# A change to a kernel

A Trainium2 kernel in raw Bass. Each change is traced through the code before it is run; then its result is given, and at the end why.

## The inputs

From the reference program:

~~~python
D_MODEL = 1024
BATCH = 1
SEQ = 1024
DEPTH = 2
GRID_W = 64
CTX_LEN = 256
HEAD_DIM = 64
ROPE_THETA = 10000.0
EPS = 1e-6
Q_BLOCK = 128
NEG_INF = -1e30
ATTN_SCALE = HEAD_DIM ** -0.5
A_HEADS = 8
A_KV_HEADS = 2
B_HEADS = 8
B_KV_HEADS = 2
B_WINDOW = 128
C_WIDTH = 512
C_CONV = 31
D_HEADS = 8
NA_KH = 8
NA_KW = 16
A_Q = A_HEADS * HEAD_DIM
A_KV = A_KV_HEADS * HEAD_DIM
B_Q = B_HEADS * HEAD_DIM
B_KV = B_KV_HEADS * HEAD_DIM
D_W = D_HEADS * HEAD_DIM
EVEN_WIDTHS = (A_Q, A_KV, A_KV, A_Q, B_Q, B_KV, B_KV, B_Q)
ODD_WIDTHS = (C_WIDTH, C_WIDTH, C_WIDTH, D_W, D_W, D_W, D_W)
EVEN_IN = sum(EVEN_WIDTHS)
ODD_IN = sum(ODD_WIDTHS)
EVEN_MIX = A_Q + B_Q
ODD_MIX = C_WIDTH + D_W
DEPTH_2 = 1
CHUNK = 64
N_MIXERS = 4
GLA_HEADS = 4
GLA_DK = (D_MODEL // 2) // GLA_HEADS
GLA_DV = D_MODEL // GLA_HEADS
GLA_GATE_RANK = 16
GLA_TAU = 16.0
GLA_IN = 2 * GLA_HEADS * GLA_DK + 2 * GLA_HEADS * GLA_DV + GLA_GATE_RANK
POOL_WINDOWS = (2, 4, 8, 16)
POOL_GROUPS = len(POOL_WINDOWS)
def setup_inputs(seed=0):
    out = dict(first_inputs(seed))
    for name, value in second_inputs(seed + 1).items():
        if name != "x":
            out[name + "_2"] = value
    return out
def setup_inputs(seed=0):
    import zlib
    import numpy as np
    out = dict(_drawn_inputs(seed))
    spreads = {}
    factors = {'mod_b': 3.976,
     'norm_g': 5.072,
     'a_q_gain': 8.0,
     'a_k_gain': 8.0,
     'b_sink': 8.0,
     'c_dw_b': 8.0,
     'c_ln_g': 7.54,
     'c_ln_b': 8.0,
     'd_rpb': 8.0,
     'ffn_norm_w_2': 4.266,
     'final_norm_w_2': 2.838,
     'gla_norm_w_2': 4.95,
     'ffn_conv_b_2': 4.321}
    for name, (base, spread) in spreads.items():
        noise = np.random.default_rng([zlib.crc32(name.encode()), seed]).standard_normal(out[name].shape)
        drawn = base * np.exp(spread * noise) if base else spread * noise
        out[name] = __import__('jax').numpy.asarray(drawn.astype(out[name].dtype))
    for name, factor in factors.items():
        out[name] = (out[name] * factor).astype(out[name].dtype)
    return out
~~~

## The kernel

This version passes the check below. Parts that the changes do not touch are left out, as marked.

~~~python
from contextlib import ExitStack
import concourse.bass as bass
from concourse import mybir
from concourse.alu_op_type import AluOpType as ALU
ACT = mybir.ActivationFunctionType
F32 = mybir.dt.float32
AX_X = mybir.AxisListType.X
P = 128
LAT, CTX, D = 1024, 256, 1024
TOK = LAT + CTX
KT = D // P
BANK = 512
SLOT = 3 * BANK
HEADS, DH, QT = 8, 64, LAT // P
EPS = 1e-6
WSLOTS = 4
UP_T, DOWN_K = 44, 22
# ... lines 18 to 20 left out
GRID = 64
D_LOCAL = 10 * GRID
D_BASE = [min(max(2 * j - 4, 0), 6) for j in range(QT)]
# ... lines 24 to 27 left out
GBASE, NW = {}, 0
for _n, _c in STREAM:
    GBASE[_n] = NW
# ... lines 31 to 38 left out
RPB_ROWS, RPB_PAD = 20, 64
def RPB_AT(h, e):
    return RPB_PAD + (h * RPB_ROWS + e) * 31 + 15
def product_tiles():
    out = [("n0", "nrm", 0), ("mod0", "mod", 0)]
    for ph in ("evA", "evB"):
# ... lines 45 to 52 left out
    out += [("evO", "res", m) for m in range(KT)]
    out += [("n1", "nrm", 0)]
# ... lines 55 to 61 left out
    out += [("odO", "res", m) for m in range(KT)]
    out += [("n2", "nrm", 0), ("n3", "nrm", 0)]
    out += [("gla", "k", m) for m in range(4)] + [("gla", "glr", 0)]
    for m in range(4):
        out += [("gla", "z", m)] + [("gla", "v", 4 * m + i) for i in range(4)]
# ... lines 67 to 73 stand in the diff
TILES = product_tiles()
TINDEX = {key: t for t, key in enumerate(TILES)}
def group_plan(sizes):
# ... lines 77 to 80 left out
    for n, (g, j) in enumerate(items):
        steps[n]["F"] = n
        at = max(at + 1, first[g + 1] + 3)
        steps[at]["B"] = n
# ... lines 85 to 100 left out
def program(nc, wall, wdown, wglr, wgate2, vec, xl_in, xc_in, consts, ropes, bmask, dmask, rpb, out):
    with ExitStack() as ctx:
        def sb(name, shape):
            return ctx.enter_context(nc.sbuf_tensor(name, shape, F32))
        def sem(name):
            return ctx.enter_context(nc.semaphore(name))
        XL = sb("x_lat", [P, KT, LAT])
        XC = sb("x_ctx", [P, KT * CTX])
        XCv = XC[:, :].rearrange("p (k n) -> p k n", k=KT)
# ... lines 110 to 114 left out
        MA = sb("mod_scale", [P, 2, KT, 2])
# ... lines 116 to 122 left out
        expanded = nc.dram_tensor("expanded_bias", (HEADS, RPB_ROWS, GRID, GRID), F32, kind="Internal").ap()
        ps = ctx.enter_context(nc.psum_tensor("ps", [P, 8 * BANK], F32))
        def area(off, *shape):
            n = 1
            for x in shape:
                n *= x
            assert off + n <= ARENA, (off, n)
            v = A[:, off:off + n]
            if len(shape) == 2:
                v = v.rearrange("p (a b) -> p a b", a=shape[0])
            return v
        def vcol(name, i=0, n=1):
            return V[:, VOFF[name] + i:VOFF[name] + i + n]
        W = area(0, WSLOTS, KT * P).rearrange("p s (k m) -> p s k m", k=KT)
# ... lines 137 to 152 left out
        HG = area(4096, KT, LAT)
# ... lines 154 to 163 left out
        SQ_B = XC[:, LAT:2 * LAT]
        def gla_o(h):
            return OUTS[:, h - 1] if h else OUT0
        R_PS, KV_PS, O_PS, SSQ_PS = 0, 2 * BANK, 4 * BANK, 6 * BANK
        BLK, NBLK = 4, GH * NCH // 4
        ACTV = area(12288, DOWN_K, LAT)
# ... lines 170 to 175 stand in the diff
        GSMALL_Wv = GSMALL_W.rearrange("p (k m) -> p k m", k=KT)
        def NSQ(ph, k):
            return {"n0": SQ, "n1": SQ, "n2": area(14336, 2, LAT), "n3": area(22648, 2, LAT),
                    "n4": area(12288, 2, LAT), "n5": area(4096, 2, LAT)}[ph][:, k % 2, :]
        def NRS(ph):
            return {"n0": RS, "n1": RS, "n2": area(12288, LAT), "n3": area(17408, LAT), "n4": area(14336, LAT),
# ... lines 182 to 187 stand in the diff
        w_mod = sem("mod_weights_used")
        late_in = [sem(f"late_mod_weights_in{i}") for i in range(3)]
        late_t = sem("late_mod_rows_summed")
        late_d = sem("late_mod_dve_step")
        ps_ready = sem("product_ready")
        ps_free = [sem(f"product_slot{i}_free") for i in range(2)]
# ... lines 194 to 197 left out
        x_in = [sem(f"residual_pair{i}_in") for i in range(KT // 2)]
        rope_in = sem("rope_in")
        table_in = sem("bias_table_expanded")
        small_in = sem("gla_small_in")
        bmask_in = sem("band_mask_in")
# ... lines 203 to 214 stand in the diff
        ms_ready = sem("mean_square_ready")
        sd_ready = sem("root_ready")
# ... lines 217 to 222 left out
        h_ready = sem("h_ready")
# ... lines 224 to 248 left out
        gm_ready = sem("gla_mix_ready")
# ... lines 250 to 256 left out
        gn_rs = sem("gla_head_reciprocal_quarters_ready")
        fa_ready = sem("ffn_conv_started")
# ... lines 259 to 264 stand in the diff
            t = TINDEX[(ph, kind, i)]
            return t, slot(t)
        NORM_CTX = ("n0", "n1")
        X_BASE = {"n1": 0, "n2": 8, "n4": 16, "n5": 24}
        G_BASE = {"cg": 10, "od_end": 26, "gla_end": 50}
        H_READY_OUT = 32
        RS_STEP = {"n1": 1, "n2": 2, "n4": 3, "n5": 4}
        SQU_BASE, b = {}, 0
        for name, n in [("n0", 7), ("n1", 6), ("ln", 3), ("n2", 6), ("n4", 6), ("n5", 6)]:
# ... lines 274 to 276 left out
        sq_order = [("n0", 8), ("evA", 5), ("n1", 8), ("ln", 4), ("n2", 8), ("n4", 8), ("n5", 8)]
# ... lines 278 to 290 left out
        XC_LOW, XC_HIGH = XC[:, 0:1024], XC[:, 1024:2048]
# ... lines 292 to 299 left out
        S_T, NM_BC, PV_O, MISC = 0, 4 * BANK, 6 * BANK, 7 * BANK
        lat_ctx = [(q, False) for q in range(QT)] + [(q, True) for q in range(2)]
        soft = {}
        for name, groups, ring, g_rows in (("A", [group_a(*x) for x in lat_ctx], LOW + HIGH, 0),
                                           ("B", [group_b(*x) for x in lat_ctx], LOW, 4)):
            items, first, plan = group_plan([len(gr["keys"]) for gr in groups])
            at = {"groups": groups, "items": items, "first": first, "plan": plan, "ring": ring[:-2], "sums": [XC_HIGH, ring[-1]],
# ... lines 307 to 313 stand in the diff
            at["misc"] = []
            for st in plan:
# ... lines 316 to 328 left out
        def misc_free(at, use):
            i = at["misc"].index(use)
            if i == 0:
                return None
            kind, g, h = at["misc"][i - 1]
# ... lines 334 to 340 stand in the diff
        D_TB = [4 * BANK, 5 * BANK]
        d_scores = sem("grid_scores_ready")
# ... lines 343 to 347 left out
        d_o_out = sem("grid_values_gated")
        d_recip = sem("grid_reciprocals_ready")
# ... lines 350 to 356 stand in the diff
        def d_chunk_tiles(c):
            return list(range(4 * c, min(4 * c + 4, 14)))
        TB, OB = 6 * BANK, 7 * BANK
        MROW = area(14336, MOD0 * P)[0:2, :]
        def mod_rows(m, n=1):
            q, r = divmod(m, 4)
            b = (TB if q == 3 else tile("mod0", "mod")[1] + q * BANK) + r * P
            return ps[0:2, b:b + n * P]
        def ring_of(g):
            i = g - GBASE["evO"]
            return g if i < 0 else g - 24 if i >= 32 else GBASE["evO"] + i // 4
        def in_ring_at(r):
            i = r - GBASE["evO"]
            return r if i < 0 else r + 24 if i >= 8 else GBASE["evO"] + 4 * i
# ... lines 371 to 378 left out
        def weights_done(g):
# ... lines 380 to 383 left out
            if ph == "evO":
                return ps_ready, TINDEX[(ph, "res", i // 4)] + 1
            if ph == "evB" and i >= 6:
                m, r = divmod(i - 6, 3)
                return (ps_ready, TINDEX[(ph, "gate", m)] + 1) if r == 0 else (late_t, 2 * m + r)
            if ph in ("evA", "evB"):
                key = (ph, "qk", i) if i < 5 else (ph, "v", TOK // P - 1) if i == 5 else (ph, "gate", i - 6)
            elif ph == "od":
                key = ((ph, "cgl" if i % 2 == 0 else "cv", i // 2) if i < 8 else (ph, "v", TOK // P - 1) if i < 12 else
                       (ph, ("cg", "dq", "dk", "dg")[(i - 12) // 4], i % 4))
            elif ph == "gla" and i >= 16:
                return r_ready, i - 15
            elif ph == "gla":
# ... lines 397 to 403 stand in the diff
        block = ctx.enter_context(nc.Block())
        @block.sync
        def _(sp):
            for dst, src in ((V[:, :], vec), (CST[:, :], consts)):
                sp.dma_start(dst, src).then_inc(first_loads, 16)
            def load_weight(g):
                r = ring_of(g)
                if r >= WSLOTS:
                    s, v = weights_done(in_ring_at(r - WSLOTS))
                    sp.wait_ge(s, v)
                sp.dma_start(A[:, (r % WSLOTS) * 1024:(r % WSLOTS + 1) * 1024], wall[g]).then_inc(w_in[r % WSLOTS], 16)
            for k in range(0, KT, 2):
                sp.dma_start(XL[:, k:k + 2, :], xl_in[:, k:k + 2, :]).then_inc(x_in[k // 2], 16)
                sp.dma_start(XCv[:, k:k + 2, :], xc_in[:, k:k + 2, :]).then_inc(x_in[k // 2], 16)
            for g in range(NW):
                if g == MOD0:
                    sp.dma_start(ROPE, ropes).then_inc(rope_in, 16)
                if g == GBASE["evO"]:
                    sp.wait_ge(qk_done, 10)
                    sp.dma_start(MASK_PREV, bmask[:, 256:384]).then_inc(bmask_in, 16)
                    sp.dma_start(MASK_NEXT, bmask[:, 0:128]).then_inc(bmask_in, 16)
                    for m in range(WSLOTS):
                        load_weight(g + 4 * m)
# ... lines 427 to 434 stand in the diff
                            sp.dma_start(late_weights(8 + i)[0], wall[g + 4 * m + 1 + i % 3].rearrange("p (k m) -> p k m", k=KT))\
                              .then_inc(late_in[i % 3], 16)
                        if 1 <= m <= WSLOTS:
                            load_weight(g + 4 * (m + 3))
                if g == GBASE["od"] + WSLOTS:
                    sp.wait_ge(hn, 2 * KT)
                    for k in range(0, KT, 2):
                        sp.dma_start(x_store[:, k:k + 2, :], XL[:, k:k + 2, :]).then_inc(x_saved, 16)
                if g == GBASE["odO"] + WSLOTS:
# ... lines 444 to 461 stand in the diff
            sp.wait_ge(outs, 16 * KT)
        @block.gpsimd
        def _(pool):
            pool.wait_ge(w_mod, MOD0)
            src = bass.AP(rpb.tensor, RPB_AT(0, 0), [[31, HEADS * RPB_ROWS], [-1, GRID], [1, GRID]])
            pool.dma_start(expanded.rearrange("h r q k -> (h r) q k"), src).then_inc(table_in, 16)
            def prob_sums(at):
                for n, (g, j) in enumerate(at["items"]):
# ... lines 470 to 474 left out
                    if j == 1:
                        if g >= 2:
                            pool.wait_ge(at["den"], g - 1)
# ... lines 478 to 481 left out
                    pool.tensor_tensor(total, one, ring[n % len(ring)], ALU.add).then_inc(at["pooled"], 1)
            prob_sums(soft["A"])
            prob_sums(soft["B"])
            pool.wait_ge(soft["B"]["mixed"], 10)
            pool.memset(U[:, :, 0:PAD], 0.0).then_inc(u_zero, 1)
            pool.memset(U[:, :, PAD + LAT:LAT + 2 * PAD], 0.0).then_inc(u_zero, 1)
            def bias(cls):
# ... lines 489 to 495 left out
                if cls == 0:
                    pool.wait_ge(table_in, 16)
                    pool.wait_ge(ps_ready, TINDEX[("od", "dg", 3)] + 1)
                def rows(q):
                    for h in (2 * q, 2 * q + 1):
                        for half in range(2):
                            e = D_BASE[qt] - 2 * qt - half + 7 + 2
                            dst = BT[64 * half:64 * half + 64, s, h * D_LOCAL:(h + 1) * D_LOCAL].rearrange("p (r c) -> p r c", r=10)
                            src = expanded[h, e:e + 10].rearrange("r q k -> q r k")
                            pool.dma_start(dst, src).then_inc(bias_in[s][q], 16)
                rows(0)
                pool.wait_ge(dmask_in[s], 16 * (cls // 2 + 1))
                for q in range(4):
# ... lines 509 to 511 left out
                    for h in (2 * q, 2 * q + 1):
                        dst = BT[:, s, h * D_LOCAL:(h + 1) * D_LOCAL]
                        pool.tensor_tensor(dst, dst, masks, ALU.add).then_inc(bias_ready, 1)
            pool.wait_ge(mix_ready, 4)
            for cls in range(5):
                bias(cls)
            pool.wait_ge(ps_ready, TINDEX[("odO", "res", KT - 1)] + 1)
            pool.memset(SMASK, 1.0).then_inc(pool_done, 1)
            pool.wait_ge(pool_done, 1)
            pool.memset(SMASK.rearrange("p (c s) -> p c s", s=CHUNK)[:, :, 0:1], 0.0).then_inc(pool_done, 1)
# ... lines 522 to 527 stand in the diff
                if t >= 2:
                    pe.wait_ge(ps_free[t % 2], t // 2)
            def wait_weight(g):
                pe.wait_ge(w_in[ring_of(g) % WSLOTS], 16 * (ring_of(g) // WSLOTS + 1))
            def product(key, g, rhs, chunks, k_ready=None):
                t, o = tile(*key)
                wait_weight(g)
                wait_slot(t)
                for k in range(KT):
                    if k_ready:
                        pe.wait_ge(*k_ready(k))
                    for c, n in chunks:
                        mm = pe.matmul(ps[:, o + c:o + c + n], W[:, ring_of(g) % WSLOTS, k, :], rhs(k, c, n),
                                       start=(k == 0), stop=(k == KT - 1))
                mm.then_inc(ps_ready, 1)
            full = ((0, 512), (512, 512), (LAT, CTX))
            lat = ((0, 512), (512, 512))
            def hrow(k, c, n):
                return H[:, k, c:c + n]
            def first_norm_sums():
# ... lines 548 to 552 left out
                mm.then_inc(ps_ready, 1)
# ... lines 554 to 565 left out
                t, o = tile(ph, "nrm")
# ... lines 567 to 610 left out
            def even_half(ph, first):
                g0 = GBASE[ph]
# ... lines 613 to 638 left out
            def grid_attention(t_next):
                for s in range(2):
                    pe.wait_ge(ps_free[s], (t_next + 1 - s) // 2)
                def scores(u):
                    qt, j = divmod(u, HEADS // 2)
                    b0 = D_BASE[qt] * GRID
# ... lines 645 to 706 left out
            def soft_attention(at, t_next):
# ... lines 708 to 734 left out
                for st, ahead in zip(at["plan"], at["plan"][1:] + [{}]):
# ... lines 736 to 749 left out
                    if "PV" in st:
# ... lines 751 to 757 left out
                        for kv in range(2):
                            for half in range(2):
# ... lines 760 to 762 left out
                                mm = pe.matmul(ps[r, o:o + 256], VE[:, kt, 64 * kv:64 * kv + 64], heads,
                                               start=(j == 0 and kv == 0), stop=(j == len(groups[g]["keys"]) - 1),
                                               skip_group_check=True)
# ... lines 766 to 798 left out
            g0 = GBASE["od"]
# ... lines 800 to 845 left out
            def hg(k, c, n):
                return HG[:, k, c:c + n]
            g0 = GBASE["gla"]
# ... lines 849 to 936 left out
            def gla_out(m, k):
                t, o = tile("glaO", "res", m)
# ... lines 939 to 941 left out
                if k == KT - 1:
                    mm.then_inc(ps_ready, 1)
            wait_weight(g1)
            for k in range(6):
                pe.wait_ge(gm_ready, k + 1)
# ... lines 947 to 952 left out
            for m in range(2):
                for k in range(6, KT):
                    pe.wait_ge(gm_ready, k + 1)
                    gla_out(m, k)
# ... lines 957 to 973 stand in the diff
        @block.scalar
        def _(act):
            count = [0]
            def link(ins):
                count[0] += 1
                ins.then_inc(act_done, 1)
                act.wait_ge(act_done, count[0])
            def ready(ph, kind, i=0):
                t, o = tile(ph, kind, i)
                act.wait_ge(ps_ready, t + 1)
                return t, o
            used = [0]
            def squares(ph):
                for k in range(KT):
                    if ph in X_BASE:
                        act.wait_ge(x_done, X_BASE[ph] + k + 1)
                    if ph == "n0":
                        act.wait_ge(x_in[k // 2], 32)
# ... lines 992 to 996 left out
                    act.activation(dst[:, 0:LAT], XL[:, k, :], ACT.Square).then_inc(sq_ready, 1)
# ... lines 998 to 1005 left out
            def modulate(layer, base):
                for k in range(KT):
                    act.wait_ge(hn, base + k + 1)
                    act.activation(H[:, k, LAT:TOK], H[:, k, LAT:TOK], ACT.Identity, bias=MOD[:, layer, k, 1:2],
                                   scale=MA[:, layer, k, 1:2])
                    act.activation(H[:, k, 0:LAT], H[:, k, 0:LAT], ACT.Identity, bias=MOD[:, layer, k, 0:1],
                                   scale=MA[:, layer, k, 0:1]).then_inc(h_ready, 1)
# ... lines 1013 to 1018 left out
            def even_half(ph, first):
                for m in range(5):
# ... lines 1021 to 1030 left out
                    else:
                        act.activation(QK[:, m, :], ps[:, o:o + TOK], ACT.Copy,
                                       scale=scale_q if m < 4 else 1.0).then_inc(ps_free[t % 2], 1)
# ... lines 1034 to 1125 left out
            for j in range(4):
                evac(("od", "dg", j), DG[:, j, :], LAT, ACT.Silu)
                for i in range(4 if j == 1 else 0):
                    act.wait_ge(ln_mul, i + 1)
                    act.activation(U[:, i, PAD:PAD + LAT], U[:, i, PAD:PAD + LAT], ACT.Silu, bias=vcol("ln_b", i),
                                   scale=vcol("ln_g", i)).then_inc(ln_act, 1)
# ... lines 1132 to 1144 left out
            def gate_chain(m):
# ... lines 1146 to 1148 left out
                act.activation(S01[:, 1, :], S01[:, 1, :], ACT.Ln, bias=1.0).then_inc(sp_ready, 1)
                act.wait_ge(gc_ready, m + 1)
                act.activation(DEC[:, m, :], S01[:, 0, :].rearrange("p (c s) -> p c s", s=CHUNK)[:, :, CHUNK - 1], ACT.Exp,
                               scale=1.0 / 16)
                act.activation(S01[:, 1, :], S01[:, 1, :], ACT.Exp, scale=1.0 / 16).then_inc(ge_ready, 1)
# ... lines 1154 to 1158 left out
            for h in range(GH):
                evac(("gla", "q", h), GQT[:, h, :], LAT, ACT.Copy, 128 ** -0.5)
                act.wait_ge(kt_ready, h + 1)
                act.activation(GKT[:, h, :], ps[:, TB:TB + LAT], ACT.Copy).then_inc(kt_free, 1)
# ... lines 1163 to 1171 left out
            for blk in range(NBLK):
                h, q = divmod(blk, 4)
                act.wait_ge(o_ready, BLK * (blk + 1))
                act.activation(gla_o(h)[:, :, q * 256:(q + 1) * 256],
                               ps[:, O_PS + (blk % 2) * BANK:O_PS + (blk % 2 + 1) * BANK].rearrange("p (a s) -> p a s", a=2), ACT.Copy)\
                   .then_inc(oe_ready, 1)
                if blk % 2 == 1:
                    m = blk // 2
                    act.wait_ge(r_ready, m + 1)
                    act.activation(GR[:, m, :], ps[:, R_PS:R_PS + LAT], ACT.Silu).then_inc(r_free, 1)
                if h and q == 0:
                    head_squares(h - 1)
                if h and q == 2:
                    head_root(h - 1)
            head_squares(3)
# ... lines 1187 to 1202 stand in the diff
        def _(dve):
            count = [0]
            def link(ins):
                count[0] += 1
                ins.then_inc(dve_done, 1)
                dve.wait_ge(dve_done, count[0])
            def ready(ph, kind, i=0):
                t, o = tile(ph, kind, i)
                dve.wait_ge(ps_ready, t + 1)
                return t, o
            def mean_square(name, i, o, t, rs, width, n):
                dve.tensor_scalar(rs, ps[:, o:o + width], 1.0 / n, EPS, ALU.mult, ALU.add).then_inc(ps_free[t % 2], 1)
                dve.wait_ge(ps_free[t % 2], t // 2 + 1)
                dve.engine_nop().then_inc(ms_ready, 1)
                dve.wait_ge(sd_ready, MS_BASE[name] + i + 1)
                link(dve.reciprocal(rs, rs))
            def add_squares(ph, k):
# ... lines 1220 to 1225 left out
                dve.tensor_tensor(NRS(ph)[:, 0:w], NRS(ph)[:, 0:w], NSQ(ph, k)[:, 0:w], ALU.add).then_inc(sq_used, 1)
                if ph == "n2":
# ... lines 1228 to 1230 left out
                    dve.tensor_tensor(NRS("n3"), NRS("n3"), NSQ("n3", k), ALU.add).then_inc(fsq_used, 1)
            def first_norm():
# ... lines 1233 to 1236 left out
                for k in range(KT):
                    dve.tensor_tensor(H[:, k, LAT:TOK], XCv[:, k, :], rs[:, LAT:TOK], ALU.mult)
                    dve.tensor_tensor(H[:, k, 0:LAT], XL[:, k, :], rs[:, 0:LAT], ALU.mult).then_inc(hn, 1)
# ... lines 1240 to 1261 left out
                t, o = tile(ph, "nrm")
# ... lines 1263 to 1309 left out
            def late_rows(i0, n):
# ... lines 1311 to 1318 left out
                for k in range(KT):
                    for a in range(2):
# ... lines 1321 to 1324 left out
                        else:
                            dve.wait_ge(late_d, n_late_d[0] - 1)
                            ins = dve.scalar_tensor_tensor(t, x, SC[:, k, a:a + 1], t, ALU.mult, ALU.add)
# ... lines 1328 to 1427 left out
            def soft_attention(at):
# ... lines 1429 to 1432 left out
                def subtract(n):
# ... lines 1434 to 1454 left out
                for st in at["plan"]:
# ... lines 1456 to 1461 left out
                    if "RC" in st:
# ... lines 1463 to 1465 left out
                        den = ps[:, MISC:MISC + 2 * HEADS].rearrange("p (h a) -> p h a", a=2)[:, :, 0]
# ... lines 1467 to 1472 left out
                    for half in range(2):
# ... lines 1474 to 1484 left out
                        if at["sink"]:
                            link(dve.tensor_tensor(nm, nm, NSINK[:, :], ALU.min))
                            dve.tensor_tensor(ST[:, g % 4, 3, :], nm, vcol("sink", 0, 8), ALU.add).then_inc(at["sink_in"], 1)
                        dve.engine_nop().then_inc(at["neg_max"], 1)
                    if "OM" in st:
                        g = st["OM"]
                        gv = mixed_in(g)
                        dve.wait_ge(at["r_bcast"], g + 1)
                        dve.wait_ge(at["o_out"], g + 1)
                        dve.tensor_tensor(gv, ps[:, MISC:MISC + BANK].rearrange("p (m q) -> p m q", m=4), gv, ALU.mult)\
                           .then_inc(at["mixed"], 1)
# ... lines 1496 to 1505 left out
                    if "B" in st:
                        subtract(st["B"])
# ... lines 1508 to 1513 left out
            soft_attention(soft["B"])
            def residual(ph, gated, next_norm):
                for m in range(KT):
                    if ph == "evO":
# ... lines 1518 to 1526 stand in the diff
                        if gated == 0:
                            dve.scalar_tensor_tensor(XCv[:, m, :], ps[:, o + LAT:o + TOK], MOD[:, 0, 16 + m, 1:2], XCv[:, m, :],
                                                     ALU.mult, ALU.add)
                        dve.scalar_tensor_tensor(XL[:, m, :], ps[:, o:o + LAT], MOD[:, gated, 16 + m, 0:1], XL[:, m, :],
                                                 ALU.mult, ALU.add).then_inc(ps_free[t % 2], 1)
                    dve.wait_ge(ps_free[t % 2], t // 2 + 1)
                    dve.engine_nop().then_inc(x_done, 1)
# ... lines 1534 to 1547 left out
            for j in range(4):
                t, o = ready("od", "cv", j)
                dve.wait_ge(sig_ready, j + 1)
                dve.tensor_tensor(U[:, j, PAD:PAD + LAT], ps[:, o:o + LAT], SG, ALU.mult).then_inc(ps_free[t % 2], 1)
                dve.wait_ge(ps_free[t % 2], t // 2 + 1)
                dve.engine_nop().then_inc(u_done, 1)
# ... lines 1554 to 1611 left out
            def head_mix(h, j):
# ... lines 1613 to 1616 left out
                dve.tensor_tensor(GR[:, 2 * h + j, :], GR[:, 2 * h + j, :], x, ALU.mult).then_inc(gm_ready, 1)
            for i in range(GH * NCH):
# ... lines 1619 to 1627 left out
                else:
                    dve.scalar_tensor_tensor(STATE[:, i % 2, :], STATE[:, (i - 1) % 2, :], DEC[:, h, c:c + 1], kv,
                                             ALU.mult, ALU.add).then_inc(st_ready, 1)
# ... lines 1631 to 1642 left out
            for quarter in range(4):
                head_reciprocal(3, quarter)
            for j in range(2):
# ... lines 1646 to 1664 stand in the diff
    import numpy as np
    import concourse.bacc as bacc
    from concourse.bass_utils import run_bass_kernel_spmd as run
# ... lines 1668 to 1684 left out
    up = tiles(x["ffn_w_up_2"][0])
# ... lines 1686 to 1693 left out
    wdown = tiles(x["ffn_w_down_2"][0])
# ... lines 1695 to 1743 left out
~~~

## The check

Each version is built for the chip and then run in the instruction-level simulator with its race detector on. The run must end, and the outputs must be finite and agree with the reference within bounds. A version can fail by a data race, a semaphore race, a deadlock, NaN or inf, wrong values, a read of memory that it has not written, or a refusal by the build. The simulator fills memory that was never written with NaN and refuses most reads of bytes that still belong to an earlier tile.

## Change 1, to the kernel above

~~~diff
--- before.py
+++ after.py
@@ -67,7 +67,6 @@
     out += [("gla", "q", m) for m in range(4)]
     out += [("glaO", "res", m) for m in range(KT)]
     out += [("n4", "nrm", 0)]
-    out += [("up", "up", m) for m in range(UP_T)]
     out += [("down", "res", m) for m in range(KT)]
     out += [("n5", "nrm", 0)]
     return out
@@ -170,6 +169,12 @@
         FACC = area(34816, 4, LAT)
         WD = [area(38912, DOWN_K, P), area(0, DOWN_K, P)]
         SG = area(36984, LAT)
+        XFLAT = XL[:, :, :].rearrange("p k n -> p (k n)")
+        T1, T3, T2, T4 = [XFLAT[:, 2048 * i:2048 * (i + 1)].rearrange("p (k n) -> p k n", k=4) for i in range(4)]
+        WD_FIRST = XFLAT[:, 4096:4096 + DOWN_K * P].rearrange("p (k m) -> p k m", k=DOWN_K)
+        C_FIRST = [area(38912, LAT), area(39936, LAT)]
+        C_SECOND = XC[:, 0:LAT]
+        S1, S24, S3 = [v.rearrange("p (k m) -> p k m", k=4) for v in (XC[:, 1024:1536], XC[:, 1536:2048], area(40960, BANK))]
         ZERO = area(41080, CTX)
         GSMALL_2 = XC[0:16, 0:512]
         GSMALL_W = XC[:, 512:512 + KT * 16]
@@ -182,6 +187,9 @@
                     "n5": area(6144, LAT)}[ph]
         RT = ST[:, 0].rearrange("p a b -> p (a b)")
         GAIN23 = MODRAW[:, 0:4, :].rearrange("p a b -> p (a b)")
+        UP_FIRST = [0, 6 * BANK]
+        def up_banks(j):
+            return [4 * ((j + 1) % 2) + x for x in range(4)]
         def up_ffn(m):
             return m // 2 + (m % 2) * DOWN_K
         w_in = [sem(f"weights_in_slot{i}") for i in range(WSLOTS)]
@@ -203,12 +211,11 @@
         dmask_in = [sem(f"grid_mask_in{i}") for i in range(2)]
         bias_in = [[sem(f"bias_rows_in{i}_heads{2 * q}_{2 * q + 1}") for q in range(4)] for i in range(2)]
         bias_ready = sem("bias_ready")
-        down_in = [sem(f"down_weights_in{i}") for i in range(2)]
+        down_in = [sem("down_weights_in_even"), sem("down_weights_in_odd"), sem("down_weights_in_first")]
         silu_c = sem("silu_c_ready")
         mod_ready = sem("modulation_ready")
         late_mod_read = sem("late_modulation_sums_read")
         rows_in_sbuf = sem("modulation_rows_in_sbuf")
-        x_back = [sem(f"residual_pair{i}_back") for i in range(KT // 2)]
         x_done = sem("residual_written")
         sq_ready = sem("squares_ready")
         sq_used = sem("squares_summed")
@@ -259,6 +266,17 @@
         fc_ready = sem("ffn_conv_ready")
         fs_ready = sem("ffn_silu_ready")
         fm_ready = sem("ffn_product_ready")
+        up_ready = sem("up_first_pair_ready")
+        h_sums = sem("up_token_half_sums_ready")
+        w_sums = sem("up_weight_sums_ready")
+        u_c11 = sem("up_block11_parts_ready")
+        u_u2 = sem("up_second_sum_ready")
+        u_u3 = sem("up_third_sum_ready")
+        u_c12 = sem("up_block12_parts_ready")
+        c11_read = sem("up_block11_read")
+        u_copied = sem("up_sums_copied")
+        c2_read = sem("up_blocks21_22_read")
+        c12_read = sem("up_block12_read")
         def slot(t):
             return (t % 2) * SLOT
         def tile(ph, kind, i=0):
@@ -307,7 +325,7 @@
                   "maxes": [XC_LOW, ring[-2]], "g_rows": g_rows,
                   "sink": name == "B"}
             for x in ("st", "filled", "masked", "maxed", "max_t", "reduced", "neg_max", "bcast", "shifted", "exped", "pooled",
-                      "pv", "o_out", "den", "recip", "r_bcast", "mixed", "sink_in", "sink_out"):
+                      "pv", "o_out", "den", "recip", "r_bcast", "mixed") + (("sink_in", "sink_out") if name == "B" else ()):
                 at[x] = sem(f"att{name}_{x}")
             at["is_masked"] = [groups[g]["keys"][j][1] is not None for g, j in items]
             at["max_before"] = [first[g] - g for g in range(len(groups) + 1)]
@@ -334,7 +352,6 @@
             return (at["reduced"], 2 * g + h + 1) if kind == "MT" else (at["recip" if kind == "DEN" else "mixed"], g + 1)
         PAIRS = QT * HEADS // 2
         WIDTH = D_LOCAL + CTX
-        XFLAT = XL[:, :, :].rearrange("p k n -> p (k n)")
         DP = XFLAT[:, 0:6 * WIDTH].rearrange("p (s a n) -> p s a n", s=3, a=2)
         DPT = area(14336, 2, 2 * WIDTH)
         D_CHUNKS = [(0, 512), (512, 128), (D_LOCAL, CTX)]
@@ -350,7 +367,6 @@
         d_r_bcast = sem("grid_reciprocals_broadcast")
         d_mixed = sem("grid_outputs_ready")
         x_saved = sem("residual_saved")
-        x_again = [sem(f"residual_pair{i}_loaded_again") for i in range(KT // 2)]
         x_store = nc.dram_tensor("residual_store", (P, KT, LAT), F32, kind="Internal").ap()
         def d_keys(qt, tile_no):
             return D_BASE[qt] // 2 + tile_no if tile_no < 5 else QT + tile_no - 5
@@ -397,7 +413,7 @@
                 key = ((ph, "k", i) if i < 4 else (ph, "v", QT - 1) if i < 8 else (ph, "v", 2 * QT - 1) if i < 12 else
                        (ph, "q", i - 12))
             elif ph == "up":
-                key = (ph, "up", i)
+                return (up_ready, i + 1) if i < 2 else (w_sums, 4 * (i // 2))
             else:
                 key = (ph, "res", i)
             return ps_ready, TINDEX[key] + 1
@@ -427,8 +443,8 @@
                     sp.wait_ge(soft["B"]["mixed"], 10)
                     for m in range(KT):
                         if m < KT // 2:
-                            sp.dma_start(XCv[:, 2 * m:2 * m + 2, :], xc_in[:, 2 * m:2 * m + 2, :]).then_inc(x_back[m], 16)
-                            sp.dma_start(XL[:, 2 * m:2 * m + 2, :], xl_in[:, 2 * m:2 * m + 2, :]).then_inc(x_back[m], 16)
+                            sp.dma_start(XCv[:, 2 * m:2 * m + 2, :], xc_in[:, 2 * m:2 * m + 2, :]).then_inc(x_in[m], 16)
+                            sp.dma_start(XL[:, 2 * m:2 * m + 2, :], xl_in[:, 2 * m:2 * m + 2, :]).then_inc(x_in[m], 16)
                         for i in range(3 * m, 3 * m + 3):
                             if m:
                                 sp.wait_ge(late_t, 8 + 3 * m)
@@ -444,18 +460,35 @@
                     sp.wait_ge(x_saved, 16 * (KT // 2))
                     sp.wait_ge(d_mixed, QT)
                     for k in range(0, KT, 2):
-                        sp.dma_start(XL[:, k:k + 2, :], x_store[:, k:k + 2, :]).then_inc(x_again[k // 2], 16)
+                        sp.dma_start(XL[:, k:k + 2, :], x_store[:, k:k + 2, :]).then_inc(x_in[k // 2], 16)
                 if not 0 <= g - GBASE["evO"] < 32:
                     load_weight(g)
+                if g in (GBASE["up"], GBASE["up"] + 1, GBASE["up"] + 2, GBASE["up"] + 3):
+                    k = 2 * (g - GBASE["up"])
+                    sp.wait_ge(x_done, X_BASE["n4"] + k + 2)
+                    sp.dma_start(x_store[:, k:k + 2, :], XL[:, k:k + 2, :]).then_inc(x_saved, 16)
             for m in range(KT):
                 if m == 0:
-                    sp.wait_ge(gm_ready, 8)
-                    sp.wait_ge(ps_ready, TINDEX[("glaO", "res", 0)] + 1)
+                    sp.wait_ge(u_u2, UP_T // 2 - 1)
+                    wd = WD_FIRST
+                else:
+                    wd = WD[m % 2 if m > 1 else 1]
                 if m == 1:
-                    sp.wait_ge(ps_ready, TINDEX[("up", "up", UP_T - 1)] + 1)
-                if m >= 2:
+                    sp.wait_ge(w_sums, 4 * (UP_T // 2 - 1))
+                if m == 2:
+                    sp.wait_ge(fm_ready, UP_T // 2)
+                    sp.wait_ge(u_u3, UP_T // 2 - 1)
+                if m >= 3:
                     sp.wait_ge(ps_ready, TINDEX[("down", "res", m - 2)] + 1)
-                sp.dma_start(WD[m % 2], wdown[m].rearrange("p (k m) -> p k m", k=DOWN_K)).then_inc(down_in[m % 2], 16)
+                sp.dma_start(wd, wdown[m].rearrange("p (k m) -> p k m", k=DOWN_K)).then_inc(down_in[m % 2 if m else 2], 16)
+                if m in (2, 3):
+                    sp.wait_ge(u_u3, UP_T // 2 - 1)
+                    if m == 2:
+                        sp.wait_ge(x_saved, 16 * KT)
+                    if m == 3:
+                        sp.wait_ge(ps_ready, TINDEX[("down", "res", 0)] + 1)
+                    for k in (2 * m - 4, 2 * m - 2) if m == 2 else (4, 6):
+                        sp.dma_start(XL[:, k:k + 2, :], x_store[:, k:k + 2, :]).then_inc(x_in[k // 2], 16)
             for k in range(KT):
                 sp.wait_ge(h_ready, H_READY_OUT + k + 1)
                 sp.dma_start(out[:, k, :], XL[:, k, :]).then_inc(outs, 16)
@@ -522,6 +555,25 @@
             pool.wait_ge(bias_ready, 5 * HEADS)
             pool.dma_start(GSMALL_W, wglr).then_inc(small_in, 16)
             pool.dma_start(GSMALL_2, wgate2).then_inc(small_in, 16)
+            for j in range(UP_T // 2 - 1):
+                g = GBASE["up"] + 2 * (j + 1)
+                a1, a2 = [W[:, ring_of(g + x) % WSLOTS] for x in range(2)]
+                for x in range(2):
+                    r = ring_of(g + x)
+                    pool.wait_ge(w_in[r % WSLOTS], 16 * (r // WSLOTS + 1))
+                if j == 0:
+                    pool.wait_ge(gm_ready, 8)
+                else:
+                    pool.wait_ge(u_u3, j)
+                pool.tensor_tensor(S1, a2[:, 0:4, :], a2[:, 4:8, :], ALU.add).then_inc(w_sums, 1)
+                pool.tensor_tensor(S3, a1[:, 0:4, :], a2[:, 0:4, :], ALU.subtract).then_inc(w_sums, 1)
+                if j:
+                    pool.wait_ge(u_c12, j)
+                pool.wait_ge(w_sums, 4 * j + 1)
+                pool.tensor_tensor(S24, S1, a1[:, 0:4, :], ALU.subtract).then_inc(w_sums, 1)
+                pool.wait_ge(w_sums, 4 * j + 3)
+                pool.wait_ge(u_u2, j + 1)
+                pool.tensor_tensor(S24, a1[:, 4:8, :], S24, ALU.subtract).then_inc(w_sums, 1)
         @block.tensor
         def _(pe):
             def wait_slot(t):
@@ -957,17 +1009,72 @@
             for m in range(2, KT):
                 product(("glaO", "res", m), g1 + m, lambda k, c, n: GR[:, k, c:c + n], lat)
             norm_sums("n4")
-            for m in range(UP_T):
-                product(("up", "up", m), GBASE["up"] + m, hg, lat, (lambda k: (h_ready, 24 + k + 1)) if m == 0 else None)
+            g0 = GBASE["up"]
+            pe.wait_ge(ps_free[0], TINDEX[("glaO", "res", KT - 1)] // 2 + 1)
+            for m in range(2):
+                wait_weight(g0 + m)
+                for k in range(KT):
+                    if m == 0:
+                        pe.wait_ge(h_ready, 24 + k + 1)
+                    for c, n in lat:
+                        o = UP_FIRST[m] + c
+                        mm = pe.matmul(ps[:, o:o + n], W[:, ring_of(g0 + m) % WSLOTS, k, :], HG[:, k, c:c + n],
+                                       start=(k == 0), stop=(k == KT - 1))
+                mm.then_inc(up_ready, 1)
+            def block_product(bank, weights, tokens, start):
+                for k in range(4):
+                    mm = pe.matmul(ps[:, bank * BANK:(bank + 1) * BANK], weights[:, k, :], tokens[:, k, :],
+                                   start=(start and k == 0), stop=(k == 3), skip_group_check=True)
+                return mm
+            h11, h21, h22 = HG[:, 0:4, 0:512], HG[:, 4:8, 0:512], HG[:, 4:8, 512:1024]
+            def last_part(j):
+                pe.wait_ge(c2_read, 2 * j + 1)
+                pe.wait_ge(w_sums, 4 * j + 4)
+                block_product(up_banks(j)[2], S24, h22, False).then_inc(u_c12, 1)
+            for j in range(UP_T // 2 - 1):
+                g = g0 + 2 * (j + 1)
+                for x in range(2):
+                    wait_weight(g + x)
+                a1, a2 = [W[:, ring_of(g + x) % WSLOTS] for x in range(2)]
+                b = up_banks(j)
+                if j == 0:
+                    pe.wait_ge(ps_free[1], TINDEX[("n4", "nrm", 0)] // 2 + 1)
+                elif j == 1:
+                    pe.wait_ge(fc_ready, 2)
+                else:
+                    pe.wait_ge(c11_read, j - 1)
+                block_product(b[1], a1[:, 4:8, :], h21, True)
+                if j:
+                    last_part(j - 1)
+                if j >= 2:
+                    pe.wait_ge(c2_read, 2 * (j - 2) + 2)
+                block_product(b[0], a1[:, 0:4, :], h11, True).then_inc(u_c11, 1)
+                if j == 0:
+                    pe.wait_ge(fc_ready, 2)
+                    pe.wait_ge(h_sums, 4)
+                block_product(b[3], a2[:, 4:8, :], T4, True)
+                pe.wait_ge(u_copied, 3 * j + 1)
+                pe.wait_ge(w_sums, 4 * j + 3)
+                block_product(b[0], S24, T2, False).then_inc(u_u2, 1)
+                if j >= 2:
+                    pe.wait_ge(c12_read, j - 1)
+                block_product(b[2], S1, T1, True)
+                pe.wait_ge(u_copied, 3 * j + 2)
+                block_product(b[0], S3, T3, False).then_inc(u_u3, 1)
+            last_part(UP_T // 2 - 2)
             for m in range(KT):
                 t, o = tile("down", "res", m)
-                pe.wait_ge(down_in[m % 2], 16 * (m // 2 + 1))
+                wd = WD_FIRST if m == 0 else WD[m % 2]
+                pe.wait_ge(down_in[m % 2 if m else 2], 16 * max((m + 1) // 2, 1))
                 wait_slot(t)
+                if m < 2:
+                    pe.wait_ge(c12_read, UP_T // 2 - 2 + m)
+                    pe.wait_ge(c2_read, 2 * (UP_T // 2 - 2 + m))
                 for k in range(DOWN_K):
                     if m == 0:
                         pe.wait_ge(fm_ready, k + 1)
                     for c, n in lat:
-                        mm = pe.matmul(ps[:, o + c:o + c + n], WD[m % 2][:, k, :], ACTV[:, k, c:c + n],
+                        mm = pe.matmul(ps[:, o + c:o + c + n], wd[:, k, :], ACTV[:, k, c:c + n],
                                        start=(k == 0), stop=(k == DOWN_K - 1))
                 mm.then_inc(ps_ready, 1)
             norm_sums("n5")
@@ -1187,16 +1294,37 @@
             head_root(3)
             squares("n4")
             root("n4", 0, RT[:, 0:8])
-            for m in range(UP_T):
-                t, o = ready("up", "up", m)
+            def scaled(m, src):
                 i = up_ffn(m)
                 if m >= 4:
                     act.wait_ge(fm_ready, m // 2 - 1)
-                act.activation(FACC[:, m % 4, :], ps[:, o:o + LAT], ACT.Identity, bias=vcol("ffn_b", i),
-                               scale=vcol("ffn_w", 3 * i + 2)).then_inc(fa_ready, 1)
-                if m % 2 == 1:
-                    act.wait_ge(fc_ready, m)
-                    act.activation(FACC[:, (m - 1) % 4, :], FACC[:, (m - 1) % 4, :], ACT.Silu).then_inc(fs_ready, 1)
+                act.activation(FACC[:, m % 4, :], src, ACT.Identity, bias=vcol("ffn_b", i), scale=vcol("ffn_w", 3 * i + 2))\
+                   .then_inc(fa_ready, 1)
+            def gate_silu(m, convs):
+                act.wait_ge(fc_ready, convs)
+                act.activation(FACC[:, m % 4, :], FACC[:, m % 4, :], ACT.Silu).then_inc(fs_ready, 1)
+            for m in range(2):
+                act.wait_ge(up_ready, m + 1)
+                scaled(m, ps[:, UP_FIRST[m]:UP_FIRST[m] + LAT])
+            for j in range(UP_T // 2 - 1):
+                i = j + 1
+                b0 = up_banks(j)[0] * BANK
+                act.wait_ge(u_c11, j + 1)
+                if j >= 2:
+                    act.wait_ge(fc_ready, 2 * (i - 2) + 2)
+                act.activation(C_FIRST[j % 2][:, 0:512], ps[:, b0:b0 + BANK], ACT.Copy).then_inc(u_copied, 1)
+                gate_silu(2 * i - 2, 2 * i if j else 1)
+                act.wait_ge(u_u2, j + 1)
+                act.activation(C_FIRST[j % 2][:, 512:1024], ps[:, b0:b0 + BANK], ACT.Copy).then_inc(u_copied, 1)
+                act.wait_ge(u_u3, j + 1)
+                if j:
+                    act.wait_ge(fc_ready, 2 * i - 1)
+                act.activation(C_SECOND[:, 0:512], ps[:, b0:b0 + BANK], ACT.Copy).then_inc(u_copied, 1)
+                act.wait_ge(c2_read, 2 * j + 2)
+                scaled(2 * i + 1, C_SECOND)
+                act.wait_ge(c12_read, j + 1)
+                scaled(2 * i, C_FIRST[j % 2])
+            gate_silu(UP_T - 2, UP_T)
             squares("n5")
             root("n5", 0, RT[:, 0:8])
         @block.vector
@@ -1518,9 +1646,11 @@
                         late_rows(8 + 3 * m, 3)
                     t, o = ready(ph, "res", m)
                     if gated == 0:
-                        dve.wait_ge(x_back[m // 2], 32)
+                        dve.wait_ge(x_in[m // 2], 64)
                     if gated == 1:
-                        dve.wait_ge(x_again[m // 2], 16)
+                        dve.wait_ge(x_in[m // 2], 80)
+                    if ph == "down":
+                        dve.wait_ge(x_in[m // 2], 96)
                     if gated is None:
                         dve.tensor_tensor(XL[:, m, :], ps[:, o:o + LAT], XL[:, m, :], ALU.add).then_inc(ps_free[t % 2], 1)
                     else:
@@ -1646,19 +1776,44 @@
                 head_mix(3, j)
             residual("glaO", None, "n4")
             norm("n4", "ffn_g", lambda k: HG[:, k, :])
-            for m in range(UP_T):
-                t, o = tile("up", "up", m)
+            dve.wait_ge(x_saved, 16 * KT)
+            h11, h12, h21, h22 = HG[:, 0:4, 0:512], HG[:, 0:4, 512:1024], HG[:, 4:8, 0:512], HG[:, 4:8, 512:1024]
+            dve.tensor_tensor(T1, h12, h11, ALU.subtract).then_inc(h_sums, 1)
+            dve.wait_ge(h_sums, 1)
+            dve.tensor_tensor(T2, h22, T1, ALU.subtract).then_inc(h_sums, 1)
+            dve.wait_ge(h_sums, 2)
+            dve.tensor_tensor(T4, T2, h21, ALU.subtract).then_inc(h_sums, 1)
+            dve.tensor_tensor(T3, h22, h12, ALU.subtract).then_inc(h_sums, 1)
+            def conv(m, src, done):
                 i = up_ffn(m)
-                dve.wait_ge(fa_ready, m + 1)
-                link(dve.scalar_tensor_tensor(FACC[:, m % 4, 1:LAT], ps[:, o:o + LAT - 1], vcol("ffn_w", 3 * i + 1),
+                dve.wait_ge(fa_ready, done)
+                link(dve.scalar_tensor_tensor(FACC[:, m % 4, 1:LAT], src[:, 0:LAT - 1], vcol("ffn_w", 3 * i + 1),
                                               FACC[:, m % 4, 1:LAT], ALU.mult, ALU.add))
-                dve.scalar_tensor_tensor(FACC[:, m % 4, 2:LAT], ps[:, o:o + LAT - 2], vcol("ffn_w", 3 * i),
+                dve.scalar_tensor_tensor(FACC[:, m % 4, 2:LAT], src[:, 0:LAT - 2], vcol("ffn_w", 3 * i),
                                          FACC[:, m % 4, 2:LAT], ALU.mult, ALU.add).then_inc(fc_ready, 1)
-                dve.wait_ge(fc_ready, m + 1)
-                dve.engine_nop().then_inc(ps_free[t % 2], 1)
-                if m % 2 == 1:
-                    dve.wait_ge(fs_ready, m // 2 + 1)
-                    dve.tensor_tensor(ACTV[:, m // 2, :], FACC[:, (m - 1) % 4, :], FACC[:, m % 4, :], ALU.mult).then_inc(fm_ready, 1)
+                dve.wait_ge(fc_ready, done)
+            def gate_product(i):
+                dve.wait_ge(fs_ready, i + 1)
+                dve.tensor_tensor(ACTV[:, i, :], FACC[:, 2 * i % 4, :], FACC[:, (2 * i + 1) % 4, :], ALU.mult).then_inc(fm_ready, 1)
+            for m in range(2):
+                conv(m, ps[:, UP_FIRST[m]:UP_FIRST[m] + LAT], m + 1)
+            for j in range(UP_T // 2 - 1):
+                i = j + 1
+                b0, b1, b2, b3 = [ps[:, x * BANK:(x + 1) * BANK] for x in up_banks(j)]
+                dve.wait_ge(u_copied, 3 * j + 1)
+                c = C_FIRST[j % 2]
+                dve.tensor_tensor(c[:, 0:512], b1, c[:, 0:512], ALU.add).then_inc(c11_read, 1)
+                gate_product(i - 1)
+                dve.wait_ge(u_copied, 3 * j + 3)
+                dve.tensor_tensor(C_SECOND[:, 512:1024], b2, C_SECOND[:, 0:512], ALU.add).then_inc(c2_read, 1)
+                dve.wait_ge(c2_read, 2 * j + 1)
+                dve.tensor_tensor(C_SECOND[:, 0:512], C_SECOND[:, 0:512], b3, ALU.subtract).then_inc(c2_read, 1)
+                conv(2 * i + 1, C_SECOND, 2 * i + 1)
+                dve.wait_ge(u_c12, j + 1)
+                dve.wait_ge(u_copied, 3 * j + 2)
+                dve.tensor_tensor(c[:, 512:1024], b2, c[:, 512:1024], ALU.add).then_inc(c12_read, 1)
+                conv(2 * i, c, 2 * i + 2)
+            gate_product(UP_T // 2 - 1)
             residual("down", None, "n5")
             norm("n5", "out_g", lambda k: XL[:, k, :])
 def kernel(**inputs):
~~~

### Trace

1. Diff in order.
   - The 44 "up" tiles leave `product_tiles`.
   - New views: T1, T3, T2, T4 and `WD_FIRST` in XL; `C_FIRST` at 38912 and 39936; `C_SECOND` in XC 0:1024; S1 and S24 in XC 1024:2048; S3 at 40960.
   - `UP_FIRST` and `up_banks` use raw PSUM banks.
   - `x_back` and `x_again` fold into `x_in`, `down_in` gets a third member, A loses its sink semaphores, and eleven semaphores are added.
   - `weights_done("up")` now waits on `up_ready` or `w_sums`.
   - SP saves XL after glaO, loads down weights under new waits, and reloads XL.
   - Pool forms weight sums, PE runs seven block products per pair, ACT copies and scales, and DVE forms token sums, combines and convolves.

2. Algebra. Take A11=`a1[:,0:4]`, A12=`a1[:,4:8]`, and A21, A22 from a2.
   - S1=A21+A22, S3=A11-A21, S24 first is S1-A11 and then A12-(S1-A11).
   - T1=B12-B11, T2=B22-T1, T4=T2-B21, T3=B22-B12.
   - Bank b0 holds A11B11, then +S2T2, then +S3T3. b1 is A12B21, b3 is A22T4, and b2 is S1T1 and later +S4B22.
   - C11 = first copy + b1. C12 = second copy + b2 after `last_part`. C22 = third copy + b2 before it. C21 = third copy - b3.
   - These are the Winograd identities with correct signs.

3. Accumulation bits. Does a start clear another open sum? Each of b0..b3 is a whole bank, and only its own first product has start=True. The Trainium skill's PSUM page says the first-matmul flag clears one 2 KiB bank, so b2 stays open safely until `last_part`.

4. First banks. Up 0 uses banks 0,1 and up 1 uses banks 6,7.
   - `up_banks(0)`=4..7. The b[1] product (bank 5) waits for n4's `ps_free[1]`, b[3] (bank 7) waits `fc_ready` 2, and b[2] (bank 6) follows it in order.
   - `up_banks(1)`=0..3, and its first product waits `fc_ready` 2.
   - The code's waits take glaO 7 as slot 0 and n4 as slot 1. Removing 44 tiles keeps parity and drops t//2 by 22, matching the removed increments.

5. Middle trip j=2, banks 4..7 again.
   - b1 waits `c11_read` 1 (j=0). b0 and b3 follow `c2_read` 2. b2 waits `c12_read` 1.
   - ACT's three reads of b0 are covered: P6 waits `u_copied` 7, P7 waits 8, and the third copy precedes `c2_read`.
   - `last_part(j)` waits `c2_read` 2j+1, which is DVE's read of b2. No bank collision is found.

6. Last trip j=20, banks 4..7; j=19 has 0..3. Down 0 in banks 0,1 waits `c12_read` 20 and `c2_read` 40. Down 1 in banks 3,4 waits 21 and 42. Those values cover both trips.

7. Weight ring. Up+4 waits `up_ready` 1 and up+6 waits `w_sums` 4. Could PE still be reading a1 or a2? The fourth pool sum waits `u_u2`, after PE's b1, b0 and b3 products, and later products of that pair read neither a1 nor a2. S1 and S3 are rewritten after `u_u3` j, and S24 after `u_c12` j; its second form waits `u_u2` j+1.

8. Cycle of waits at trip j. PE's `last_part(j-1)` needs `c2_read` (ACT's third copy of j-1, from `u_u3` j) and `w_sums` 4j (from `u_u2` j). ACT then waits `u_c11`, and its `gate_silu` needs `fc_ready` 2i, given after `u_c12` j. Pool's third sum also waits `u_c12` j. All lie behind in each queue, and weights two pairs back are already free. No deadlock.

9. Counts. ACT scales 0,1,3,2,5,4 and DVE convolves in the same order, with done=2i+1 then 2i+2. `C_FIRST` reuse waits 2(i-2)+2, the finished conv of trip j-2. `C_SECOND` reuse waits 2i-1. FACC reuse waits `fm_ready` m//2-1. The final `gate_silu(42,44)` gives `fs_ready` 22. These agree.

10. XL save. SP waits `x_done` 18,20,22,24 and saves four pairs, taking `x_saved` from 64 to 128, and DVE waits 128 before T1. glaO weights are all loaded before those waits, so SP does not block them. Reloads bring each `x_in` from 32 to 64, 80 and 96, each stage after the previous one was consumed, so no mixed increments meet a wait.

11. Down weights.
   - `WD_FIRST` covers XFLAT 4096:6912, over T2 and T4, and waits `u_u2` 21.
   - WD[1] waits `w_sums` 84. WD[0] ends at 41728 and waits `fm_ready` 22 and `u_u3` 21, covering `C_FIRST` and S3.
   - XL 0..3 reload after `u_u3` 21, and XL 4..7 after down 0. Residual 4 needs a reload issued after down 1, so it can proceed.
   - PE's `down_in` values for m=0..5 are 16,16,16,32,32,48, on matching members.

12. Space and operands. S3 ends at 41472, below WD[0]'s 41728, which already fitted. It overlaps ZERO; Pool first writes it after `gm_ready` 8. The old wait on glaO 0 is gone for this region, and the array layout there is left out. Each DVE instruction has one PSUM input at most; Pool touches SBUF only. Semaphores change by +12-10=+2; the starting total is left out, though the folding looks sized to the semaphore limit.

13. Same-engine order on DVE. T1 reads HG 0..3 and overwrites XL 0,1, both touched by `norm("n4")` on DVE. The printed wait between them is only `x_saved`. T2 waits `h_sums` 1, but T1 itself names neither `h_ready` nor `hn`. The Trainium skill's Vector page says an unsemaphored read after write is unsafe back to back, and that one intervening operation removes the staleness. HG 3 is probably followed by four more row writes. A strict detector could still object, since `late_rows` waits explicitly for an operation two back. The body of `norm` is left out, so a wait there cannot be excluded; this stays open.

14. Weighing. Algebra, banks, counts and reload order all close. fp32 Winograd adds modest rounding only. The riskiest new access is T1's write into XL. `dve.wait_ge(x_saved, 16 * KT)` closes it against the save DMA, while closure against norm's own reads rests on unprinted lines. The forecast is a pass, with a data race at T1 as the main alternative.

Verdict before the run: it passes the check (chance of passing: 68 in 100).

### Result

The version passed the check. It also gave the right result on a Trainium2 chip.

## Why change 1 passed

A near version failed with a semaphore race:

~~~text
SemaphoreRace: SP (I-469) increments semaphore 136:down_weights_in0 from 16 to 32 and is not ordered after PE (I-8471)'s wait for it >= 16, which can be met by SP (I-464) (incremented it to 16) and also by this update: on hardware the wait may pass after either.
~~~

From that version to this one:

~~~diff
--- before.py
+++ after.py
@@ -212,5 +212,5 @@
         bias_in = [[sem(f"bias_rows_in{i}_heads{2 * q}_{2 * q + 1}") for q in range(4)] for i in range(2)]
         bias_ready = sem("bias_ready")
-        down_in = [sem(f"down_weights_in{i}") for i in range(2)]
+        down_in = [sem("down_weights_in_even"), sem("down_weights_in_odd"), sem("down_weights_in_first")]
         silu_c = sem("silu_c_ready")
         mod_ready = sem("modulation_ready")
@@ -481,5 +481,5 @@
                 if m >= 3:
                     sp.wait_ge(ps_ready, TINDEX[("down", "res", m - 2)] + 1)
-                sp.dma_start(wd, wdown[m].rearrange("p (k m) -> p k m", k=DOWN_K)).then_inc(down_in[m % 2], 16)
+                sp.dma_start(wd, wdown[m].rearrange("p (k m) -> p k m", k=DOWN_K)).then_inc(down_in[m % 2 if m else 2], 16)
                 if m in (2, 3):
                     sp.wait_ge(u_u3, UP_T // 2 - 1)
@@ -1066,5 +1066,5 @@
                 t, o = tile("down", "res", m)
                 wd = WD_FIRST if m == 0 else WD[m % 2]
-                pe.wait_ge(down_in[m % 2], 16 * (m // 2 + 1))
+                pe.wait_ge(down_in[m % 2 if m else 2], 16 * max((m + 1) // 2, 1))
                 wait_slot(t)
                 if m < 2:
~~~

The riskiest place is the early down-weight prefetch. Before the change, even tile 2 waited for `("down", "res", 0)`, whose `ps_ready` PE gives after its own `down_in` wait. Now `if m >= 3` keeps that kind of wait, and m = 2 waits only for `fm_ready` 22 and `u_u3` 21. PE can satisfy both before it reaches the `down_in` wait of tile 0: its last contribution is `last_part(20)`, which stands just before that loop.

In the near version, m = 0 and m = 2 both raised `down_in[0]`. PE's wait for 16 could therefore be met by either DMA. The message says this: 16 to 32 by I-469 is not ordered after I-8471's wait, which I-464 can also meet. The loads are likely m = 2 and m = 0.

Here `down_in[m % 2 if m else 2]` gives the first load its own semaphore, and PE selects the same member, with counts from `16 * max((m + 1) // 2, 1)`. Loads 3 to 7 wait for the product two tiles back, hence after the previous wait on their member. The deciding rule is in the message. The Trainium skill's DMA page adds that two DMAs in flight on one semaphore can fill a count before either has landed.

The trace in hindsight. The forecast was right. Step 11 decided this place, with correct counts 16,16,16,32,32,48 "on matching members". It never asked whether load 2 is ordered after PE's wait for load 0, so it verified the values without naming the hazard that the third member removes.

Step 13's doubt about T1 after `norm("n4")` rested on the left-out norm body and on "probably". The pass shows that the simulator finds no race there; the correct chip run supports this without proving the order. Step 12's remark on the semaphore limit was a guess, since the starting total is not printed; the build accepted the total. Its view of the layout around S3 also rested on left-out lines.

To carry over. When a DMA prefetch is moved earlier by replacing its wait on the consumer, check that each later increment of its semaphore is still ordered after the earlier wait on it or after the increments which that wait counted, or that the early load has its own semaphore.
